# A change to a kernel

A Trainium2 kernel in raw Bass. Each change is traced through the code before it is run; then its result is given, and at the end why.

## The inputs

From the reference program:

~~~python
D_MODEL = 2048
BATCH = 1
SEQ = 256
DEPTH = 2
DEC_BATCH = 8
DEC_SEQ = 4
PAST_LEN = 2048
PAGE_SIZE = 128
EXPAND = 2
D_INNER = EXPAND * D_MODEL
N_AB = (DEPTH + 1) // 2
N_C = DEPTH // 2
CHUNK = 64
EPS = 1e-6
GLA_WIDTH = D_INNER // 2
GLA_HEADS = 4
GLA_DK = GLA_WIDTH // 2 // GLA_HEADS
GLA_DV = GLA_WIDTH // GLA_HEADS
GLA_QK = GLA_HEADS * GLA_DK
GLA_LOWRANK = 16
GLA_GATE_TEMP = 16.0
ML_WIDTH = D_INNER // 2
ML_HEADS = 4
ML_DK = ML_WIDTH // 2 // ML_HEADS
ML_DV = ML_WIDTH // ML_HEADS
ML_QK = ML_HEADS * ML_DK
ML_CONV = 4
AB_SPLITS = (GLA_QK, GLA_QK, GLA_WIDTH, GLA_WIDTH, GLA_LOWRANK,
             ML_QK, ML_QK, ML_WIDTH, ML_WIDTH, ML_WIDTH, ML_HEADS, ML_HEADS)
AB_IN = 2 * GLA_QK + 2 * GLA_WIDTH + GLA_LOWRANK + 2 * ML_QK + 3 * ML_WIDTH + 2 * ML_HEADS
SSD_HEAD_DIM = 64
SSD_HEADS = D_INNER // SSD_HEAD_DIM
SSD_GROUPS = 8
SSD_HPG = SSD_HEADS // SSD_GROUPS
SSD_STATE = 128
SSD_CONV = 4
SSD_CONV_DIM = D_INNER + 2 * SSD_GROUPS * SSD_STATE
~~~

The reference program's inputs, by name, type and shape:

~~~text
x_prompt: float32 [1, 256, 2048]
x_sample: float32 [8, 4, 2048]
state_gla: float32 [1, 8, 4, 256, 512]
state_mlstm_c: float32 [1, 8, 4, 256, 512]
state_mlstm_n: float32 [1, 8, 4, 256]
state_mlstm_m: float32 [1, 8, 4]
state_mlstm_conv: float32 [1, 8, 3, 2048]
state_ssm: float32 [1, 8, 64, 64, 128]
state_ssm_conv: float32 [1, 8, 3, 6144]
norm_ab: float32 [1, 2048]
w_in_ab: float32 [1, 2048, 14360]
gla_w_a2: float32 [1, 16, 1024]
gla_b_a: float32 [1, 1024]
gla_norm: float32 [1, 2048]
mlstm_conv_w: float32 [1, 4, 2048]
mlstm_conv_b: float32 [1, 2048]
mlstm_b_i: float32 [1, 4]
mlstm_b_f: float32 [1, 4]
mlstm_norm: float32 [1, 2048]
w_out_ab: float32 [1, 4096, 2048]
norm_c: float32 [1, 2048]
w_in_c: float32 [1, 2048, 10304]
ssd_conv_w: float32 [1, 4, 6144]
ssd_conv_b: float32 [1, 6144]
ssd_dt_bias: float32 [1, 64]
ssd_a_log: float32 [1, 64]
ssd_d: float32 [1, 64]
ssd_norm: float32 [1, 4096]
w_out_c: float32 [1, 4096, 2048]
final_norm: float32 [2048]
~~~

## The kernel

This version passes the check below. Parts that the changes do not touch are left out, as marked.

~~~python
from contextlib import ExitStack
import concourse.bass as bass
import numpy as np
from concourse import mybir
from concourse.alu_op_type import AluOpType as ALU
F32 = mybir.dt.float32
F32R = mybir.dt.float32r
U32 = mybir.dt.uint32
ACT = mybir.ActivationFunctionType
P = 128
D = 2048
TP, NB, TD = 256, 8, 4
TS = NB * TD
PAIR = 2 * TD
T = TP + TS
S0 = TP
KT = D // P
HD = 4
DK, DV = 256, 512
GW = 256
UK = 4
UNITS = 4
RAW = 4
EPS = 1e-6
CH = 64
SSD_H, SSD_P, SSD_N, SSD_G = 64, 64, 128, 8
CT = 48
C_NAB, C_NC, C_FN, C_GN, C_MN, C_BA, C_MCB = 0, 16, 32, 48, 64, 80, 88
C_MCW, C_SN, C_D = 128, 192, 224
C_SCW, C_SCB = 256, 512
def scw_col(tap):
    return C_SCW + (tap // 2) * 128 + (tap % 2) * CT
class Steps:
    def __init__(self, eng, sem):
        self.eng, self.sem, self.n = eng, sem, 0
    def then_wait(self, ins):
        ins.then_inc(self.sem, 1)
        self.n += 1
        self.eng.wait_ge(self.sem, self.n)
    def restart(self):
        self.eng.sem_clear(self.sem)
        self.n = 0
class Core:
    def __init__(self, nc, ctx):
        self.nc, self.ctx = nc, ctx
        sb, ps = self.sb, self.ps
        self.xn_hi = sb("xn_hi", [P, KT, T], F32R)
        self.xn_lo = sb("xn_lo", [P, KT, T], F32R)
        self.w_raw = sb("w_raw", [P, RAW, UK, GW])
        self.w_hi = sb("w_hi", [P, UNITS, UK, GW], F32R)
        self.w_lo = sb("w_lo", [P, UNITS, UK, GW], F32R)
# ... lines 52 to 56 left out
        self.pmask, self.pseg, self.pair = sb("placed_mask", [P, TS]), sb("placed_seg", [P, NB]), sb("pair_of_batch", [P, 2])
        self.fold = sb("fold", [P, TS])
        self.keep = sb("keep", [P, T])
        self.parT = sb("parT", [P, 640])
        self.bank = [ps(f"bank{i}", [P, 512]) for i in range(8)]
    def sb(self, name, shape, dt=F32, ctx=None):
        return (ctx or self.ctx).enter_context(self.nc.sbuf_tensor(name, shape, dt))
    def ps(self, name, shape):
# ... lines 65 to 75 stand in the diff
    act.activation(core.w_hi[:, j], core.w_raw[:, j % RAW], ACT.Copy).then_inc(ws["hi"], 1)
def split_lo_unit(dve, core, ws, quad, j):
    dve.wait_ge(ws["hi"], quad * UNITS + (j + 1))
    dve.tensor_tensor(core.w_lo[:, j], core.w_raw[:, j % RAW], core.w_hi[:, j].bitcast(F32),
                      ALU.subtract).then_inc(ws["split"], 1)
def project_unit(pe, core, ws, quad, j, hi, lo, kt0, banks, first, last):
    pe.wait_ge(ws["split"], quad * UNITS + (j + 1 + RAW))
    for m in range(2):
        for kk in range(UK):
            k = kt0 + UK * j + kk
            col = slice(P * m, P * m + P)
            f = first and j == 0 and kk == 0
            e = last and j == UNITS - 1 and kk == UK - 1
            pe.matmul(banks[m][:, 0:T], core.w_hi[:, j, kk, col], hi[:, k], start=f, stop=False)
# ... lines 90 to 95 stand in the diff
def split_lo(dve, core, ws, quad):
    for j in range(UNITS):
        split_lo_unit(dve, core, ws, quad, j)
def rsqrt_act(act, out, var, steps):
    steps.then_wait(act.activation(out, var, ACT.Ln))
    return act.activation(out, out, ACT.Exp, scale=-0.5)
def rsqrt_newton(dve, r, var, tmp, steps):
    steps.then_wait(dve.tensor_tensor(tmp, r, r, ALU.mult))
    steps.then_wait(dve.scalar_tensor_tensor(tmp, tmp, -0.5, var, ALU.mult, ALU.mult))
    return dve.scalar_tensor_tensor(r, tmp, 1.5, r, ALU.add, ALU.mult)
def samples(ap, width=TD):
    return ap.rearrange("p (b t) -> p b t", t=width)
def samples2(ap, width=TD):
    return ap.rearrange("p k (b t) -> p k b t", t=width)
class NormJob:
    def __init__(self, core, sem, tag, xT, wcol, sq, var, r, tmp, y=None):
        self.core, self.xT, self.wcol, self.y = core, xT, wcol, y
        self.sq, self.var, self.r, self.tmp = sq, var, r, tmp
        self.ready, self.squared, self.scaled, self.high, self.var_ok, self.r0, self.done, self.sq_free, self.total = (
            sem(f"{tag}_{n}") for n in "x_ready squared scaled high variance r_first normed sq_free total".split())
        self.root = sem(f"{tag}_root")
        self.stored = [sem(f"{tag}_x_stored{q}") for q in range(KT // 4)]
    def store(self, sp, dst, q):
        sp.wait_ge(self.ready, 4 * q + 4)
        sp.dma_start(dst[:, 4 * q:4 * q + 4], self.xT[:, 4 * q:4 * q + 4]).then_inc(self.stored[q], 16)
# ... lines 121 to 139 left out
    def vector_columns(self, dve, bank, steps):
        var, r = self.var[:, 0:6], self.r[:, 0:6]
        dve.wait_ge(self.total, 1)
        dve.tensor_scalar(var, bank[:, 0:6], 1.0 / D, EPS, ALU.mult, ALU.add).then_inc(self.var_ok, 1)
        dve.wait_ge(self.r0, 1)
        rsqrt_newton(dve, r, var, self.var[:, 16:22], steps).then_inc(self.root, 1)
# ... lines 146 to 148 left out
    def tensor_total(self, pe, bank):
        pe.wait_ge(self.sq_free, KT)
        pe.matmul(bank[:, 0:T], self.core.ones[:], self.tmp[:], start=True, stop=True).then_inc(self.total, 1)
    def scalar_r(self, act, steps, then=None):
        act.wait_ge(self.var_ok, 1)
        rsqrt_act(act, self.r[:], self.var[:], steps).then_inc(self.r0, 1)
        if then is not None:
            then()
        if self.y is None:
            for i in range(0, KT, 4):
                act.wait_ge(self.scaled, i // 4 + 1)
                act.activation(self.core.xn_hi[:, i:i + 4], self.xT[:, i:i + 4], ACT.Copy).then_inc(self.high, 1)
    def vector(self, dve, bank, steps, between=None):
# ... lines 162 to 182 left out
    def rest(self, dve, k):
        c = self.core
        dve.wait_ge(self.high, k // 4 + 1)
        dve.tensor_tensor(c.xn_lo[:, k:k + 4], self.xT[:, k:k + 4], c.xn_hi[:, k:k + 4].bitcast(F32), ALU.subtract
                          ).then_inc(self.done, 1)
def gate_product(pe, core, hi, lo, out, normed, done):
    for k in range(KT):
        if k % 4 == 0:
            pe.wait_ge(normed, k // 4 + 1)
        pe.matmul(out, hi[:, k], core.xn_hi[:, k], start=k == 0, stop=False)
        pe.matmul(out, hi[:, k], core.xn_lo[:, k], start=False, stop=False)
        ins = pe.matmul(out, lo[:, k], core.xn_hi[:, k], start=False, stop=k == KT - 1)
    ins.then_inc(done, 1)
def gate_weights(core, ctx):
    return [core.sb("gate_" + n, [P, KT, 96], d, ctx) for n, d in (("w", F32), ("w_hi", F32R), ("w_lo", F32R))]
def raw_high(act, core, xT, wcol, k):
    return act.activation(core.xn_hi[:, k], xT[:, k], ACT.Copy, scale=core.parT[:, wcol + k:wcol + k + 1])
def raw_low(dve, core, xT, wcol, k):
    return dve.scalar_tensor_tensor(core.xn_lo[:, k], xT[:, k], core.parT[:, wcol + k:wcol + k + 1],
                                    core.xn_hi[:, k].bitcast(F32), ALU.mult, ALU.subtract)
RAWQ = 2
def setup(nc, core, io, scr, ws, gw, first, r):
    with ExitStack() as tmp:
        sb = lambda n, s, d=F32: core.sb(n, s, d, tmp)
        sem = lambda n: nc.alloc_semaphore(name="su_" + n)
        xr = sb("x_rows", [P, 3, D])
        xT = sb("su_xT", [P, KT, T])
        par = sb("par_rows", [P, 5, P])
# ... lines 211 to 213 left out
        sq, var, t1 = sb("su_sq", [P, KT, T]), sb("su_var", [P, T]), sb("su_t", [P, T])
        x_in = [sem(f"x_in{q}") for q in range(4)]
        stored = [sem(f"x_stored{q}") for q in range(4)]
# ... lines 217 to 221 left out
        B = core.bank
# ... lines 223 to 239 left out
        def _(sp):
# ... lines 241 to 251 left out
            for quad in range(2, RAWQ + 2):
                for j in range(UNITS):
                    c0 = 2048 + (quad - 2) * GW if quad < 4 else 4096
# ... lines 255 to 307 left out
            dve.sem_inc(ws["split"], RAW)
# ... lines 309 to 353 left out
            act.sem_inc(ws["used"], UNITS)
# ... lines 355 to 399 left out
        def _(pe):
# ... lines 401 to 414 left out
            def total(half):
# ... lines 416 to 447 left out
    return dict(hist=sb("ml_history", [P, 16, 24]),
                acol=sb("ml_a_cols", [P, 3, 4]), dcol=sb("ml_decay_cols", [NB, 4]),
                nrow=sb("ml_n_rows", [NB, 4 * DK]), nT=sb("ml_nT", [P, 8, NB]), front=sb("proj_front", [P, 4, T]), root=sb("first_root", [P, T]))
# ... lines 451 to 453 left out
        self.core, self.io, self.out, self.scr, self.g = core, io, out, scr, g
# ... lines 455 to 476 left out
        out, scr, m = self.out, self.scr, self.m
# ... lines 478 to 485 left out
    def scalar(self, act, at, st):
        if at == (2, 0):
            act.wait_ge(self.fu_d, 1)
            st.then_wait(act.activation(self.fa[:], self.fr[:], ACT.Abs))
            st.then_wait(act.activation(self.fa[:], self.fa[:], ACT.Exp, scale=-1.0))
            act.activation(self.fa[:], self.fa[:], ACT.Ln, bias=1.0).then_inc(self.fl_d, 1)
        if at == (3, 0):
            act.wait_ge(self.u_d, 8)
            st.then_wait(act.activation(self.au[:], self.mn[:], ACT.Abs))
        if at == (3, 1):
            st.then_wait(act.activation(self.au[:], self.au[:], ACT.Exp, scale=-1.0))
            act.wait_ge(self.rows_d, 1)
            act.activation(self.dex[:], self.R[:, R_DEC:R_N], ACT.Exp).then_inc(self.dx_d, 1)
        if at == (3, 2):
            act.activation(self.au[:], self.au[:], ACT.Ln, bias=1.0).then_inc(self.sp_d, 1)
    def tensor(self, pe, at):
        core, B = self.core, self.core.bank
# ... lines 503 to 524 left out
        core, g, B = self.core, self.g, self.core.bank
# ... lines 526 to 576 left out
            dve.tensor_copy(g["hist"][:].rearrange("p t c -> p (t c)"), B[5][:, 0:384])
# ... lines 578 to 587 left out
def ab_mixers(nc, core, io, out, scr, g, ws):
    with ExitStack() as tmp:
        sb = lambda n, s, d=F32: core.sb(n, s, d, tmp)
        sem = lambda n: nc.alloc_semaphore(name="ab_" + n)
# ... lines 592 to 610 left out
        CP = 3 + TP + NB * 7
# ... lines 612 to 614 left out
        var, r, t1 = (sb(n, [P, T]) for n in ("var", "r", "t1"))
# ... lines 616 to 632 left out
        gw = sb("out_dt_w", [P, KT, 64])
        cqf = cq[:].rearrange("p m c -> p (m c)")
        op.place([cqf[:, c:c + 2 * T].rearrange("p (m t) -> p m t", t=T) for c in (0, 2 * T)] + [Ek[:], kf[:]], *bufs[:2])
        rest = OutRest(nc, core, sem, io, out, scr, op, gw, *bufs[2:], None)
        block = tmp.enter_context(nc.Block())
        B = core.bank
# ... lines 639 to 647 left out
        def turns(eng, written_out=False):
# ... lines 649 to 663 left out
        def load_head(sp, ml, h, q0, first=0):
# ... lines 665 to 1019 left out
            act.sem_inc(s["proj_free"], 4)
# ... lines 1021 to 1067 left out
        def v_gla_factors(dve, h, st):
# ... lines 1069 to 1071 left out
            prod = lambda c0, n, x: dve.tensor_tensor(DD[:, :, c0:c0 + n], DD[:, :, c0:c0 + n], x, ALU.mult)
# ... lines 1073 to 1098 left out
                    dve.tensor_copy(hv, g["hist"][:, bass.ds(h * 2 + (8 * k + m), 1), :].rearrange("p o (b t) -> p (o b) t", t=3))
# ... lines 1100 to 1157 left out
        def v_part(dve, slot, ml, h, H, st):
            if slot == 0:
# ... lines 1160 to 1176 left out
                c0 = C_MN if ml else C_GN
# ... lines 1178 to 1204 left out
                dve.tensor_scalar(var[:], B[6][:, 0:T], 1.0 / DV, EPS, ALU.mult, ALU.add).then_inc(s["var_ok"], 1)
# ... lines 1206 to 1297 left out
Q_OUT_AB, Q_SSD, Q_OUT_C = 56, 72, 112
OG = D // GW
class OutProj:
    def __init__(self, core, sem, io, scr, ws, last, par0):
        self.core, self.ws, self.last, self.par0 = core, ws, last, par0
        self.q0 = Q_OUT_C if last else Q_OUT_AB
        self.w = io["w_out_c" if last else "w_out_ab"][0].rearrange("(k p) c -> p k c", p=P)
        self.scr, self.x_src = scr, scr["x1T" if last else "x0T"]
        self.o_in = [sem(f"out_o_in{c}") for c in range(8)]
        self.o_high, self.o_split = sem("out_o_high"), sem("out_o_split")
        self.x_in = [sem(f"out_x_in{i}") for i in range(4)]
# ... lines 1309 to 1314 left out
        half, og = (n // OG, n % OG) if isinstance(n, int) else (1, n - OG)
        k = KT * half + UK * j
        load_unit(sp, self.core, self.ws, n + self.q0, j, self.w[:, k:k + UK, bass.ds(og * GW, GW)])
    def chunk(self, c):
        hi, lo = (self.core.xn_hi, self.core.xn_lo) if c < 4 else (self.o2_hi, self.o2_lo)
# ... lines 1320 to 1323 left out
    def high_o(self, act, c):
        hi, lo = self.chunk(c)
        act.wait_ge(self.o_in[c], 16)
        act.activation(hi, lo.bitcast(F32), ACT.Copy).then_inc(self.o_high, 1)
    def low_o(self, dve, c):
        hi, lo = self.chunk(c)
        dve.wait_ge(self.o_high, c + 1)
        dve.tensor_tensor(lo, lo.bitcast(F32), hi.bitcast(F32), ALU.subtract).then_inc(self.o_split, 1)
    def load_x(self, sp, og):
        if og >= 4:
            sp.wait_ge(self.x_out[og % 4], 16)
        sp.dma_start(self.slots[og % 4], self.x_src[:, 2 * og:2 * og + 2]).then_inc(self.x_in[og % 4], 16)
    def store_x(self, sp, og):
        sp.wait_ge(self.summed, og + 1)
        sp.dma_start(self.scr["xhT"][:, 2 * og:2 * og + 2], self.slots[og % 4]).then_inc(self.x_out[og % 4], 16)
    def project(self, pe, n, j):
        c = self.core
        hi, lo = (c.xn_hi, c.xn_lo) if isinstance(n, int) and n < OG else (self.o2_hi, self.o2_lo)
        if isinstance(n, int) and n % OG == 0:
            pe.wait_ge(self.o_split, j + 4 * (n // OG) + 1)
        par = (n + self.par0) % 2 if isinstance(n, int) else None
        project_unit(pe, c, self.ws, n + self.q0, j, hi, lo, 0, self.pairs[par], True, True)
    def add_half(self, dve, og):
        dve.wait_ge(self.ws["used"], (self.q0 + og + 2) * UNITS)
        dve.wait_ge(self.x_in[og % 4], 16 * (og // 4 + 1))
        x, pair = self.slots[og % 4], self.pairs[(og + self.par0) % 2]
# ... lines 1350 to 1355 stand in the diff
        self.last, self.q0, self.xT, self.sq = op.last, op.q0 + OG, xT, sq
# ... lines 1357 to 1366 stand in the diff
    def sync(self, sp):
        op, norm, io, out = self.op, self.norm, self.io, self.out
        for j in range(UNITS):
            op.load_weights(sp, OG + 1, j)
        op.store_x(sp, OG - 1)
# ... lines 1372 to 1374 left out
        if self.last:
            for f in range(4):
                for j in range(3):
                    n = 3 * f + j
                    sp.wait_ge(self.y_rows[n % 2], n // 2 + 1)
                    if j < 2:
                        sp.dma_start(out["y_p"][0, j * P:(j + 1) * P, f * 512:(f + 1) * 512], self.rows[:, n % self.RS]
                                     ).then_inc(self.saved[n % self.RS], 16)
                    else:
                        sp.dma_start(out["y_s"].rearrange("b t c -> (b t) c")[:, f * 512:(f + 1) * 512], self.rows[0:TS, n % self.RS]
                                     ).then_inc(self.saved[n % self.RS], 16)
            for i in range(self.RS):
                sp.wait_ge(self.saved[i], 16 * 12 // self.RS)
        else:
# ... lines 1389 to 1397 stand in the diff
        pool.dma_start(self.xT[:], self.scr["xhT"]).then_inc(self.x_in, 16)
        if self.gw is not None:
            pool.dma_start(self.gw[:], self.io["w_in_c"][0].rearrange("(k p) c -> p k c", p=P)[:, :, 10240:10304]).then_inc(self.gw_in, 16)
            pool.wait_ge(self.gw_in, 16)
    def t_group(self, pe, og, par):
        op = self.op
        if isinstance(og, int) and og < 2:
            pe.wait_ge(op.summed, OG - 1 + og)
        else:
            pe.wait_ge(self.norm.ready, og * 2 - 2)
        for j in range(UNITS):
            if isinstance(og, int) and og == 0:
                pe.wait_ge(op.o_split, 4 + j + 1)
            project_unit(pe, self.core, op.ws, og + self.q0, j, op.o2_hi, op.o2_lo, 0, op.pairs[(par + op.par0) % 2], True, True)
    def tensor(self, pe):
        core, norm = self.core, self.norm
        B = core.bank
        self.t_group(pe, 0, 0)
        self.t_group(pe, 1, 1)
        if self.last:
            for og in range(2, OG):
                self.t_group(pe, og, og % 2)
                if 4 <= og < OG - 1:
                    self.t_rows(pe, og - 4, 0, 4)
            self.t_rows(pe, 3, 0, 2)
# ... lines 1423 to 1434 stand in the diff
            n = 3 * f + j
            w_ = P if j < 2 else TS
# ... lines 1437 to 1443 left out
    def raw_rows(self, act, f):
        for j in range(3):
# ... lines 1446 to 1448 left out
            act.activation(self.rows[0:k, n], self.core.bank[5 + j][0:k, :], ACT.Copy).then_inc(self.raw, 1)
# ... lines 1450 to 1454 left out
    def rows_out(self, eng, scaled, n):
        k = P if n % 3 < 2 else TS
        if n < 9:
            eng.wait_ge(self.raw, n + 1)
            src = self.rows[0:k, n]
        else:
            eng.wait_ge(self.turned, n + 1)
            src = self.core.bank[5 + n % 3][0:k, :]
        scaled(self.rows[0:k, n], src, self.norm.r[0:k, 2 * (n % 3):2 * (n % 3) + 1]).then_inc(self.y_rows[n % 2], 1)
    def a_squares(self, act, tiles, n):
        norm = self.norm
        for i in range(2):
            if not (isinstance(n, int) and n < 4):
                act.wait_ge(norm.sq_free, n + i - 3)
            act.wait_ge(norm.ready, n + i + 1)
            slot = (n + i) % 4 if isinstance(n, int) else tiles[1] + i
            act.activation(self.sq[:, slot:slot + 1], self.xT[:, bass.ds(n + i, 1)], ACT.Square).then_inc(norm.squared, 1)
    def scalar(self, act):
        core, ws, q0, norm = self.core, self.op.ws, self.q0, self.norm
        st = Steps(act, self.act_s)
        if self.last:
            for og in range(OG):
                if og < OG - 1:
                    split_hi(act, core, ws, q0 + og + 1)
                self.a_squares(act, None, 2 * og)
                self.a_weigh(act, 2 * og)
                if 4 <= og < OG - 1:
                    self.raw_rows(act, og - 4)
            norm.scalar_columns(act, st)
            act.wait_ge(norm.root, 1)
# ... lines 1485 to 1504 stand in the diff
        for m in range(2):
            x = self.xT[:, bass.ds(og * 2 + m, 1)].rearrange("p o t -> p (o t)")
            dve.tensor_tensor(x, op.pairs[(par + op.par0) % 2][m][:, 0:T], x, ALU.add).then_inc(norm.ready, 1)
    def v_sums(self, dve, n, slot):
        for i in range(2):
            self.norm.vector_sum(dve, n + i, slot + i)
# ... lines 1511 to 1516 stand in the diff
                dve.wait_ge(self.x_in, 16)
            if og:
                self.v_sums(dve, 0, 0)
            self.v_group(dve, og, og)
        with dve.Fori(1, OG // 2 - 1) as pr:
            for par in range(2):
                split_lo(dve, core, ws, pr * 2 + (q0 + par + 1))
# ... lines 1524 to 1545 stand in the diff
    if skip:
        sb("skip", [P, skip // 4])
    xT, sq = sb("xT", [P, KT, T]), sb("sq", [P, 4, T])
    var, r, t1 = (sb(n, [P, T]) for n in ("var", "r", "t1"))
    return o2_hi, o2_lo, xT, sq, var, r, t1, (sb("rows", [P, 12, 512]) if last else None)
K_C0, K_C1, K_CS, K_C01, K_D0, K_D1, K_DS, K_W0, K_W1, K_ES, K_N = range(11)
def layer1_buffers(core, ctx):
    return dict(hist=core.sb("ssd_history", [P, CT, 24], F32, ctx), cols=core.sb("ssd_cols", [P, K_N, SSD_H], F32, ctx))
class Gates1:
    def __init__(self, core, sem, io, scr, g, ctx, gap):
        self.core, self.io, self.scr, self.g = core, io, scr, g
        sb = lambda n, s, d=F32: core.sb("g1_" + n, s, d, ctx)
        self.crow, self.par = sb("conv_rows", [24, 6144]), sb("params", [64, 8])
# ... lines 1559 to 1577 left out
    def scalar(self, act, k, st):
        if k == 0:
            act.wait_ge(self.s_in, 32)
            act.activation(self.par[:, 1:2], self.par[:, 1:2], ACT.Exp)
            act.wait_ge(self.u_d, 1)
            st.then_wait(act.activation(self.au[:], self.dt[:], ACT.Abs))
            st.then_wait(act.activation(self.au[:], self.au[:], ACT.Exp, scale=-1.0))
            act.activation(self.au[:], self.au[:], ACT.Ln, bias=1.0).then_inc(self.sp_d, 1)
        if k == 2:
            act.wait_ge(self.wx_d, 1)
            act.activation(self.wx[:], self.wx[:], ACT.Exp)
            act.activation(self.we[:, TS:2 * TS], self.we[:, TS:2 * TS], ACT.Exp).then_inc(self.wx_e, 1)
    def tensor(self, pe, k):
        core, B = self.core, self.core.bank
        if k == 3:
            pe.wait_ge(self.r_in, 16)
            for t in range(CT):
                i = pe.transpose(B[5 + t // 16][:, 24 * (t % 16):24 * (t % 16) + 24], self.crow[:, t * P:(t + 1) * P],
                                 core.ident[0:24, 0:24])
            i.then_inc(self.turned, 1)
        if k == 5:
            pe.wait_ge(self.pad_d, 1)
            pe.wait_ge(self.hist, 1)
            for n in range(K_N):
# ... lines 1602 to 1618 stand in the diff
            st.then_wait(dve.tensor_scalar(c[:], dt[:], par[:, 1:2], None, ALU.mult))
            st.then_wait(dve.tensor_tensor_scan(c[:], keep2[:], c[:], 0.0, ALU.mult, ALU.add))
            dve.tensor_scalar(au[:], c[:], -1.0, None, ALU.mult).then_inc(self.nc_d, 1)
            dve.tensor_scalar(we[:, TS:2 * TS], c[:, S0:T], -1.0, None, ALU.mult)
            st.then_wait(dve.tensor_tensor(tot[:, 0:1], c[:, P - 1:P], c[:, TP - 1:TP], ALU.add))
# ... lines 1624 to 1642 left out
                ins = dve.tensor_copy(g["hist"][:, 16 * i:16 * i + 16].rearrange("p t c -> p (t c)"), B[5 + i][:, 0:384])
# ... lines 1644 to 1648 left out
def ssd_mixer(nc, core, io, out, scr, g, ws):
    with ExitStack() as tmp:
        sb = lambda n, s, d=F32: core.sb("ssd_" + n, s, d, tmp)
        sem = lambda n: nc.alloc_semaphore(name="ssd_" + n)
        CP = 3 + TP + NB * 7
# ... lines 1654 to 1667 left out
        xp, cy, cth = (sb(n, [P, 6, CP]) for n in ("conv_in", "conv_out", "conv_tanh"))
# ... lines 1669 to 1675 left out
        var, r, t1 = (sb(n, [P, T]) for n in ("var", "r", "t1"))
        pst = sb("prompt_state", [P, 4, P])
        tail = sb("tail", [P, 6, 27])
        tailr = stT[:].rearrange("p s c -> p (s c)")[0:27, 0:768]
        cw, cc, wn, dd = sb("conv_w", [P, 6, 5]), sb("cols_cur", [P, K_N, 8]), sb("norm_w", [P, 4]), sb("d_cur", [P, 4])
# ... lines 1681 to 1687 stand in the diff
        tmp.close()
        with ExitStack() as over:
            g1 = Gates1(core, sem, io, scr, g, over, ahead)
        op = OutProj(core, sem, io, scr, ws, True, 1)
# ... lines 1692 to 1694 left out
        rest = OutRest(nc, core, sem, io, out, scr, op, None, *bufs[2:], rows)
        block = tmp.enter_context(nc.Block())
        B = core.bank
        pairs = [(B[0], B[1]), (B[2], B[3])]
        wv = io["w_in_c"][0].rearrange("(k p) c -> p k c", p=P)
        NG, SL = SSD_G, 5
# ... lines 1701 to 1721 left out
            b, n = at(job, G)
            eng.wait_ge(full[b], n + 1)
            return B[4 + b]
# ... lines 1725 to 1730 stand in the diff
                for gg in range(1, NG):
                    yield gg, gg - 1
            else:
                with eng.Fori(1, NG - 1) as gg:
                    yield gg, gg - 1
                yield NG - 1, NG - 2
# ... lines 1737 to 1753 stand in the diff
        @block.sync
        def _(sp):
            g1.sync(sp)
# ... lines 1757 to 1759 left out
            for n in range(OG + 1):
                for j in range(UNITS):
                    if n == 1:
                        sp.wait_ge(ws["used"], Q_OUT_C * UNITS + (j + 1))
# ... lines 1764 to 1961 left out
        def t_out(pe, G):
            t_step(pe, 0, G)
            for i in range(OG):
                if i < 2:
                    pe.wait_ge(s["proj_free"], NG * SL + i - 1)
# ... lines 1967 to 1972 left out
            rest.tensor(pe)
        @block.tensor
        def _(pe):
            for gg, G in turns(pe, True):
# ... lines 1977 to 1986 stand in the diff
                            t_step(pe, 0, G)
                        if gg is not None and i == 0 and j == 0 and G is not None:
# ... lines 1989 to 1996 stand in the diff
                            t_step(pe, 4 * i + j, G)
        def left_over(gg, k):
            return isinstance(gg, int) and gg == NG - 1 and k == 19
        def a_evac(act, gg, i):
# ... lines 2001 to 2006 stand in the diff
                bk = pairs[i % 2][m]
                if i < 3:
                    act.activation(xp[:, 2 * i + m, 3:3 + TP], bk[:, 0:TP], ACT.Copy)
                    ins = act.activation(samples(xp[:, 2 * i + m, 3 + TP:], 7)[:, :, 3:7], samples(bk[:, S0:T]), ACT.Copy)
                else:
                    ins = act.activation(z[:, 2 * i - 6 + m], bk[:, 0:T], ACT.Copy)
            ins.then_inc(s["proj_free"], 1)
        def a_step(act, k, G, st):
            if k == 1:
                bk = wait_full(act, "stack", G)
                act.activation(xw3[:], bk[0:96, :], ACT.Copy)
                act.activation(xsr[96:128], bk[96:128, :], ACT.Copy).then_inc(free[at("stack", 0)[0]], 1)
            if k == 2:
                bk = wait_full(act, "brow", G)
                act.activation(brow[:].rearrange("p j n -> p (j n)"), bk[:, 0:256], ACT.Copy).then_inc(s["brow"], 1)
# ... lines 2022 to 2084 left out
        def _(act):
            st = Steps(act, s["act"])
            for gg, G in turns(act):
                st.restart()
# ... lines 2089 to 2104 stand in the diff
                            a_step(act, 4 * i + j, G, st)
                        if gg is not None:
                            a_prep(act, 4 * i + j, gg, st)
        def v_prep(dve, k, gg, st):
            parts = ((slice(0, 4), gg * 4, 4), (slice(4, 5), gg + 32, 1), (slice(5, 6), gg + 40, 1))
            if k == 8:
                dve.wait_ge(s["conv_in_used"], gg + 1)
                for t, t0, n in parts:
                    hv = samples2(xp[:, t, 3 + TP:], 7)[:, :, :, 0:3]
                    dve.tensor_copy(hv, samples2(g["hist"][:, bass.ds(t0, n), :], 3))
                    for tap in range(5):
                        c0 = scw_col(tap) if tap < 4 else C_SCB
# ... lines 2117 to 2137 left out
            if k == 17:
# ... lines 2139 to 2149 left out
                hi = stack[:].bitcast(F32R)
# ... lines 2151 to 2255 left out
        def v_out(dve, G, st):
# ... lines 2257 to 2262 left out
            for i in range(OG):
                for j in range(UNITS):
# ... lines 2265 to 2267 left out
                    if i == OG - 1:
                        op.low_o(dve, 4 + j)
                op.add_half(dve, i)
            rest.vector(dve)
# ... lines 2272 to 2296 stand in the diff
                                dve.memset(xsr[0:96], 0.0)
# ... lines 2298 to 2304 stand in the diff
        core = Core(nc, ctx)
        scr = {n: nc.dram_tensor(f"scr_{n}", s, F32).ap() for n, s in
               (("x0T", [P, KT, T]), ("x1T", [P, KT, T]), ("xhT", [P, KT, T]), ("oT", [P, 32, T]), ("gcum", [P, 8, T]), ("ml_rows", [4, R_N]),
                ("negc", [SSD_H, T]), ("we", [SSD_H, 2 * TS]))}
        ws = weight_sems(lambda n: ctx.enter_context(nc.semaphore(n)), "all")
        with ExitStack() as layer:
            g = layer0_buffers(core, layer)
            with ExitStack() as early:
                gw = gate_weights(core, early)
# ... lines 2314 to 2330 left out
def kernel(**inputs):
# ... lines 2332 to 2335 left out
    for name in _INS:
        a = np.ascontiguousarray(inputs[name])
        arrays[f"in_{name}"] = a
        io[name] = nc.dram_tensor(f"in_{name}", a.shape, mybir.dt.from_np(a.dtype), kind="ExternalInput").ap()
# ... lines 2340 to 2343 left out
~~~

## The check

Each version is built for the chip and then run in the instruction-level simulator with its race detector on. The run must end, and the outputs must be finite and agree with the reference within bounds. A version can fail by a data race, a semaphore race, a deadlock, NaN or inf, wrong values, a read of memory that it has not written, or a refusal by the build. The simulator fills memory that was never written with NaN and refuses most reads of bytes that still belong to an earlier tile.

## Change 1, to the kernel above

~~~diff
--- before.py
+++ after.py
@@ -65,11 +65,19 @@
         return self.ctx.enter_context(self.nc.psum_tensor(name, shape, F32))
 def weight_sems(sem, tag):
     return dict(arrived=[sem(f"{tag}_w_arrived{j}") for j in range(RAW)], hi=sem(f"{tag}_w_hi"),
-                split=sem(f"{tag}_w_split"), used=sem(f"{tag}_w_used"), turns=sem(f"{tag}_w_turns"))
+                split=sem(f"{tag}_w_split"), used=sem(f"{tag}_w_used"), turns=sem(f"{tag}_w_turns"),
+                pair=[sem(f"{tag}_w_pair{j}") for j in range(RAW)])
 def load_unit(sp, core, ws, quad, j, src):
     sp.wait_ge(ws["split"], quad * UNITS + (j + 1))
     sp.sem_inc(ws["turns"], 1)
     sp.dma_start(core.w_raw[:, j % RAW], src).then_inc(ws["arrived"][j % RAW], 16)
+def load_pair_unit(sp, core, ws, quad, j, srcs):
+    sp.wait_ge(ws["split"], quad * UNITS + (j + 1))
+    sp.sem_inc(ws["turns"], 1)
+    for t, arrived in ((0, ws["pair"][j % RAW]), (1, ws["arrived"][j % RAW])):
+        sp.dma_start(core.w_raw[:, j % RAW, :, t * P:(t + 1) * P], srcs[t]).then_inc(arrived, 16)
+def pair_arrived(act, ws, gg, j):
+    act.wait_ge(ws["pair"][j % RAW], gg * (16 * UNITS // RAW) + 16 * (j // RAW + 1))
 def split_hi_unit(act, core, ws, quad, j):
     act.wait_ge(ws["arrived"][j % RAW], quad * (16 * UNITS // RAW) + 16 * (j // RAW + 1))
     act.wait_ge(ws["used"], quad * UNITS + (j + 1))
@@ -90,6 +98,30 @@
             pe.matmul(banks[m][:, 0:T], core.w_hi[:, j, kk, col], lo[:, k], start=False, stop=False)
             ins = pe.matmul(banks[m][:, 0:T], core.w_lo[:, j, kk, col], hi[:, k], start=False, stop=e)
     ins.then_inc(ws["used"], 1)
+def project_last(pe, core, ws, quad, hi, lo, banks, tile_used):
+    j = UNITS - 1
+    pe.wait_ge(ws["split"], quad * UNITS + (j + 1 + RAW))
+    for kk in range(UK):
+        k = UK * j + kk
+        for m in range(2):
+            col = slice(P * m, P * m + P)
+            pe.matmul(banks[m][:, 0:T], core.w_hi[:, j, kk, col], hi[:, k], start=False, stop=False)
+            pe.matmul(banks[m][:, 0:T], core.w_hi[:, j, kk, col], lo[:, k], start=False, stop=False)
+            ins = pe.matmul(banks[m][:, 0:T], core.w_lo[:, j, kk, col], hi[:, k], start=False, stop=kk == UK - 1)
+        ins.then_inc(tile_used if kk < UK - 1 else ws["used"], 1)
+def swap_high_last(act, core, ws, quad, xT, tile_used, high):
+    for kk in range(UK):
+        k = KT - UK + kk
+        if kk < UK - 1:
+            act.wait_ge(tile_used, kk + 1)
+        else:
+            act.wait_ge(ws["used"], (quad + 2) * UNITS)
+        act.activation(core.xn_hi[:, k], xT[:, k], ACT.Copy).then_inc(high, 1)
+def swap_low_last(dve, core, xT, high, normed):
+    for kk in range(UK):
+        k = KT - UK + kk
+        dve.wait_ge(high, UNITS + kk)
+        dve.tensor_tensor(core.xn_lo[:, k], xT[:, k], core.xn_hi[:, k].bitcast(F32), ALU.subtract).then_inc(normed, 1)
 def split_hi(act, core, ws, quad):
     for j in range(UNITS):
         split_hi_unit(act, core, ws, quad, j)
@@ -1350,6 +1382,8 @@
         for m in range(2):
             ins = dve.tensor_tensor(x[:, m], pair[m][:, 0:T], x[:, m], ALU.add)
         ins.then_inc(self.summed, 1)
+def raw_banks(core):
+    return [(core.bank[6], core.bank[7]), (core.bank[2], core.bank[3])]
 class OutRest:
     def __init__(self, nc, core, sem, io, out, scr, op, gw, xT, sq, var, r, t1, rows):
         self.nc, self.core, self.io, self.out, self.scr, self.op, self.gw = nc, core, io, out, scr, op, gw
@@ -1357,10 +1391,11 @@
         self.rows = rows
         self.RS = 12
         self.weighed, self.raw = sem("rest_weighed"), sem("rest_raw_rows")
-        self.saved = [sem(f"rest_saved{i}") for i in range(self.RS)]
+        self.saved = [sem(f"rest_saved{i}") for i in range(self.RS)] if self.last else []
         self.x_in, self.dve_s, self.act_s, self.turned = (sem("rest_" + n) for n in "x_in dve act turned".split())
         self.y_rows = [sem("rest_y_rows_vector"), sem("rest_y_rows_scalar")]
         self.gw_in, self.gw_hi, self.gw_lo, self.prod = (sem("rest_" + n) for n in "gate_w_in gate_w_hi gate_w_lo product".split())
+        self.raw_hi, self.raw_lo, self.tile_used = (sem("rest_" + n) for n in "raw_high raw_low tile_used".split())
         self.wh, self.wl = (x[:].rearrange("p k t -> p (k t)")[:, 0:KT * 64].rearrange("p (k c) -> p k c", c=64)
                             for x in (op.o2_hi, op.o2_lo))
         self.norm = NormJob(core, sem, "rest_norm", xT, C_FN if self.last else C_NC, sq, var, r, t1, xT if self.last else None)
@@ -1389,9 +1424,14 @@
             for q in range(3):
                 norm.store(sp, self.scr["x1T"], q)
             wc = io["w_in_c"][0].rearrange("(k p) c -> p k c", p=P)
+            for i in range(2):
+                for j in range(UNITS):
+                    c0 = 4096 + GW * i
+                    load_unit(sp, self.core, op.ws, Q_SSD + i, j, wc[:, UK * j:UK * j + UK, c0:c0 + GW])
+            norm.store(sp, self.scr["x1T"], 3)
             for j in range(UNITS):
-                load_unit(sp, self.core, op.ws, Q_SSD, j, wc[:, UK * j:UK * j + UK, 4096:4096 + GW])
-            norm.store(sp, self.scr["x1T"], 3)
+                k = slice(UK * j, UK * j + UK)
+                load_pair_unit(sp, self.core, op.ws, Q_SSD + 2, j, [wc[:, k, c0:c0 + P] for c0 in (8192, 9216)])
     def gpsimd(self, pool):
         for i in range(4):
             pool.wait_ge(self.op.x_out[i], 32)
@@ -1423,12 +1463,21 @@
             norm.tensor_columns(pe, B[4])
             self.t_rows(pe, 3, 2, 4)
         else:
-            with pe.Fori(1, OG // 2) as pr:
-                self.t_group(pe, pr * 2, 0)
-                self.t_group(pe, pr * 2 + 1, 1)
-            norm.tensor_total(pe, B[4])
+            for og in range(2, OG):
+                self.t_group(pe, og, og % 2)
+            for j in range(UNITS):
+                self.t_raw(pe, 0, j)
+                if j == 1:
+                    norm.tensor_total(pe, B[5])
             pe.wait_ge(self.gw_lo, 1)
-            gate_product(pe, core, self.wh, self.wl, B[4][0:64, 0:T], norm.done, self.prod)
+            gate_product(pe, core, self.wh, self.wl, B[4][0:64, 0:T], self.raw_lo, self.prod)
+            for j in range(UNITS - 1):
+                self.t_raw(pe, 1, j)
+            project_last(pe, core, self.op.ws, Q_SSD + 1, core.xn_hi, core.xn_lo, raw_banks(core)[1], self.tile_used)
+    def t_raw(self, pe, n, j):
+        core = self.core
+        pe.wait_ge(self.raw_lo, UK * j + UK)
+        project_unit(pe, core, self.op.ws, Q_SSD + n, j, core.xn_hi, core.xn_lo, 0, raw_banks(core)[n], True, True)
     def t_rows(self, pe, f, m0, m1):
         core = self.core
         for j in range(3):
@@ -1485,20 +1534,30 @@
             for n in range(1, 12, 2):
                 self.rows_out(act, lambda o, i, r: act.activation(o, i, ACT.Copy, scale=r), n)
             return
-        for og in range(2):
+        for og in range(OG):
             split_hi(act, core, ws, q0 + og + 1)
+            for k in (2 * og, 2 * og + 1):
+                act.wait_ge(norm.ready, k + 1)
+                raw_high(act, core, self.xT, C_NC, k).then_inc(self.raw_hi, 1)
             self.a_squares(act, None, 2 * og)
-        with act.Fori(1, OG // 2 - 1) as pr:
-            for par in range(2):
-                split_hi(act, core, ws, pr * 2 + (q0 + par + 1))
-                self.a_squares(act, (None, 2 * par), pr * 4 + 2 * par)
-        for og in (OG - 2, OG - 1):
-            split_hi(act, core, ws, q0 + og + 1)
-            self.a_squares(act, None, 2 * og)
+        quad = Q_SSD + 1
         act.wait_ge(self.gw_in, 16)
         act.wait_ge(ws["used"], (q0 + OG + 1) * UNITS)
         act.activation(self.wh, self.gw[:], ACT.Copy).then_inc(self.gw_hi, 1)
-        norm.scalar_r(act, st)
+        split_hi_unit(act, core, ws, quad, 0)
+        split_hi_unit(act, core, ws, quad, 1)
+        act.wait_ge(norm.var_ok, 1)
+        rsqrt_act(act, norm.r[:], norm.var[:], st).then_inc(norm.r0, 1)
+        split_hi_unit(act, core, ws, quad, 2)
+        split_hi_unit(act, core, ws, quad, 3)
+        for c in range(UNITS - 1):
+            act.wait_ge(norm.scaled, c + 1)
+            act.wait_ge(ws["used"], (quad + 1) * UNITS + c + 1)
+            act.activation(core.xn_hi[:, 4 * c:4 * c + 4], self.xT[:, 4 * c:4 * c + 4], ACT.Copy).then_inc(norm.high, 1)
+            pair_arrived(act, ws, 0, c)
+            split_hi_unit(act, core, ws, quad + 1, c)
+        act.wait_ge(norm.scaled, UNITS)
+        swap_high_last(act, core, ws, quad, self.xT, self.tile_used, norm.high)
     def v_group(self, dve, og, par):
         op, norm = self.op, self.norm
         dve.wait_ge(op.ws["used"], og * UNITS + (self.q0 + 2) * UNITS)
@@ -1511,6 +1570,12 @@
     def vector(self, dve):
         core, ws, q0, norm = self.core, self.op.ws, self.q0, self.norm
         st = Steps(dve, self.dve_s)
+        if self.last:
+            self.v_last(dve, st)
+        else:
+            self.v_first(dve, st)
+    def v_last(self, dve, st):
+        core, ws, q0, norm = self.core, self.op.ws, self.q0, self.norm
         for og in range(2):
             split_lo(dve, core, ws, q0 + og + 1)
             if og == 0:
@@ -1524,22 +1589,56 @@
                 self.v_sums(dve, pr * 4 + (2 * par - 2), 2 - 2 * par)
                 self.v_group(dve, pr * 2 + par, par)
         for og in (OG - 2, OG - 1):
-            if not (self.last and og == OG - 1):
+            if og < OG - 1:
                 split_lo(dve, core, ws, q0 + og + 1)
             self.v_sums(dve, 2 * og - 2, 2 - 2 * (og % 2))
             self.v_group(dve, og, og % 2)
         self.v_sums(dve, KT - 2, 2)
-        if self.last:
-            norm.vector_columns(dve, core.bank[4], st)
-            dve.wait_ge(norm.root, 1)
-            for n in range(0, 12, 2):
-                self.rows_out(dve, lambda o, i, r: dve.tensor_scalar(o, i, r, None, ALU.mult), n)
-            return
-        def gate_low():
-            dve.wait_ge(self.gw_hi, 1)
-            dve.tensor_tensor(self.wl, self.gw[:], self.wh.bitcast(F32), ALU.subtract).then_inc(self.gw_lo, 1)
-        norm.vector(dve, core.bank[4], st, gate_low)
-        dve.wait_ge(norm.done, KT // 4)
+        norm.vector_columns(dve, core.bank[4], st)
+        dve.wait_ge(norm.root, 1)
+        for n in range(0, 12, 2):
+            self.rows_out(dve, lambda o, i, r: dve.tensor_scalar(o, i, r, None, ALU.mult), n)
+    def v_raw(self, dve, og):
+        for k in (2 * og, 2 * og + 1):
+            dve.wait_ge(self.raw_hi, k + 1)
+            raw_low(dve, self.core, self.xT, C_NC, k).then_inc(self.raw_lo, 1)
+    def v_first(self, dve, st):
+        core, ws, q0, norm = self.core, self.op.ws, self.q0, self.norm
+        for og in range(OG):
+            for j in range(UNITS - 1 if og == OG - 1 else UNITS):
+                split_lo_unit(dve, core, ws, q0 + og + 1, j)
+            if og == 0:
+                dve.wait_ge(self.x_in, 16)
+            else:
+                self.v_sums(dve, 2 * og - 2, 2 - 2 * (og % 2))
+                self.v_raw(dve, og - 1)
+            self.v_group(dve, og, og % 2)
+        split_lo_unit(dve, core, ws, Q_SSD, UNITS - 1)
+        self.v_raw(dve, OG - 1)
+        self.v_sums(dve, KT - 2, 2)
+        dve.wait_ge(self.gw_hi, 1)
+        dve.tensor_tensor(self.wl, self.gw[:], self.wh.bitcast(F32), ALU.subtract).then_inc(self.gw_lo, 1)
+        quad = Q_SSD + 1
+        split_lo_unit(dve, core, ws, quad, 0)
+        split_lo_unit(dve, core, ws, quad, 1)
+        dve.wait_ge(norm.total, 1)
+        dve.tensor_scalar(norm.var[:], core.bank[5][:, 0:T], 1.0 / D, EPS, ALU.mult, ALU.add).then_inc(norm.var_ok, 1)
+        dve.wait_ge(norm.r0, 1)
+        st.then_wait(rsqrt_newton(dve, norm.r[:], norm.var[:], norm.tmp[:], st))
+        dve.tensor_copy(core.bank[5][:, 0:T], norm.r[:])
+        split_lo_unit(dve, core, ws, quad, 2)
+        split_lo_unit(dve, core, ws, quad, 3)
+        for c in range(UNITS):
+            dve.wait_ge(norm.stored[c], 16)
+            for k in range(4 * c, 4 * c + 4):
+                w = core.parT[:, C_NC + k:C_NC + k + 1]
+                ins = dve.scalar_tensor_tensor(self.xT[:, k], self.xT[:, k], w, norm.r[:], ALU.mult, ALU.mult)
+            ins.then_inc(norm.scaled, 1)
+        for c in range(UNITS - 1):
+            norm.rest(dve, 4 * c)
+            split_lo_unit(dve, core, ws, quad + 1, c)
+        swap_low_last(dve, core, self.xT, norm.high, norm.done)
+        dve.wait_ge(norm.done, UNITS - 1 + UK)
 def rest_buffers(core, tag, ctx, last, skip):
     sb = lambda n, s, d=F32: core.sb(f"{tag}_{n}", s, d, ctx)
     o2_hi, o2_lo = sb("o_hi", [P, KT, T], F32R), sb("o_lo", [P, KT, T], F32R)
@@ -1602,17 +1701,18 @@
                 i = pe.transpose(B[5 + n // 8][:, 64 * (n % 8):64 * (n % 8) + 64], self.pad[:, n * P:(n + 1) * P],
                                  core.ident[0:64, 0:64])
             i.then_inc(self.turned, 1)
-    def vector(self, dve, k, st):
+    def vector(self, dve, k, st, root=None):
         core, g, B = self.core, self.g, self.core.bank
         par, dt, au, c, keep2, wx = self.par, self.dt, self.au, self.c, self.keep2, self.wx
         pad, we, tot = self.pad, self.we, self.tot
         cs = samples(c[:, S0:T])
         if k is None:
+            st.then_wait(dve.tensor_tensor(dt[:], B[4][0:64, 0:T], root[0:64], ALU.mult))
+            dve.wait_ge(self.s_in, 32)
+            dve.tensor_scalar(dt[:], dt[:], par[:, 0:1], None, ALU.add).then_inc(self.u_d, 1)
             dve.memset(pad[:], 0.0)
             st.then_wait(dve.tensor_copy(keep2[:], core.keep[0:64]))
             dve.memset(keep2[:, P:P + 1], 0.0)
-            dve.wait_ge(self.s_in, 32)
-            dve.tensor_scalar(dt[:], B[4][0:64, 0:T], par[:, 0:1], None, ALU.add).then_inc(self.u_d, 1)
         if k == 1:
             dve.wait_ge(self.sp_d, 1)
             st.then_wait(dve.scalar_tensor_tensor(dt[:], dt[:], 0.0, au[:], ALU.max, ALU.add))
@@ -1681,7 +1781,6 @@
         s = {n: sem(n) for n in ("proj_free conv_in_used conv tanh prep stacks nb_in args exps decays we_in we_used "
                                  "st_used brow xsd tanh_z zg gated squared o_ready o_stored r_first pst_out pst_stored "
                                  "tails tail_out upd dve act pool_w decayed sq_sum").split()}
-        b_arrived = [sem(f"b_arrived{j}") for j in range(RAW)]
         full = [sem(f"bank{4 + i}_full") for i in range(4)]
         free = [sem(f"bank{4 + i}_free") for i in range(4)]
         st_in, st_out = [sem(f"state_in{i}") for i in range(2)], [sem(f"state_out{i}") for i in range(2)]
@@ -1725,6 +1824,7 @@
         def fill(job):
             return B[4 + at(job, 0)[0]], full[at(job, 0)[0]]
         TAIL_STEPS = (14, 16)
+        TURN_1 = {9: 3, 12: 5}
         def turns(eng, written_out=False):
             yield 0, None
             if written_out:
@@ -1737,17 +1837,14 @@
             yield None, NG - 1
         def load_group(sp, gg):
             for i in range(SL):
-                if isinstance(gg, int) and gg == 0 and i == 0:
+                if isinstance(gg, int) and gg == 0 and i < 3:
                     continue
                 for j in range(UNITS):
                     k = slice(UK * j, UK * j + UK)
                     quad = gg * SL + (Q_SSD + i)
                     if i == 2:
                         srcs = [wv[:, k, bass.ds(gg * P + (8192 + 1024 * t), P)] for t in range(2)]
-                        sp.wait_ge(ws["split"], quad * UNITS + (j + 1))
-                        sp.sem_inc(ws["turns"], 1)
-                        for t, arrived in ((0, b_arrived[j % RAW]), (1, ws["arrived"][j % RAW])):
-                            sp.dma_start(core.w_raw[:, j % RAW, :, t * P:(t + 1) * P], srcs[t]).then_inc(arrived, 16)
+                        load_pair_unit(sp, core, ws, quad, j, srcs)
                     else:
                         c0 = (4096, 4096 + GW, None, 0, GW)[i]
                         load_unit(sp, core, ws, quad, j, wv[:, k, bass.ds(gg * 512 + c0, GW)])
@@ -1977,10 +2074,10 @@
                 if gg is None:
                     t_out(pe, G)
                     continue
-                for i in range(SL):
+                for i in range(2 if G is None else 0, SL):
                     if gg is not None:
                         n = gg * SL + (i - 1)
-                        if i > 1 or (i == 1 and G is not None):
+                        if i > 2 or (i > 0 and G is not None):
                             pe.wait_ge(s["proj_free"], n)
                     for j in range(UNITS):
                         if G is not None and i == 0 and j == 0:
@@ -1989,8 +2086,10 @@
                             pe.wait_ge(s["proj_free"], gg * SL)
                         if gg is not None:
                             project_unit(pe, core, ws, gg * SL + (Q_SSD + i), j, core.xn_hi, core.xn_lo, 0, pairs[i % 2], True, True)
-                            if G is None:
-                                g1.tensor(pe, 4 * i + j)
+                            if G is None and 4 * i + j in TURN_1:
+                                if 4 * i + j == 9:
+                                    pe.wait_ge(s["proj_free"], 1)
+                                g1.tensor(pe, TURN_1[4 * i + j])
                             if 4 * i + j in TAIL_STEPS:
                                 t_tail(pe, TAIL_STEPS.index(4 * i + j), gg)
                         if G is not None and i + j > 0:
@@ -2001,6 +2100,8 @@
             act.wait_ge(ws["used"], gg * (SL * UNITS) + (Q_SSD + i + 2) * UNITS)
             if i == 0:
                 act.wait_ge(s["conv_in_used"], gg + 1)
+            if i == 2 and isinstance(gg, int) and gg == 0:
+                act.wait_ge(s["proj_free"], 2)
             if i == 3:
                 act.wait_ge(s["zg"], gg)
             for m in range(2):
@@ -2089,16 +2190,20 @@
                 if gg is None:
                     a_out(act, G, st)
                     continue
-                for i in range(SL):
+                if G is None:
+                    pair_arrived(act, ws, 0, UNITS - 1)
+                    split_hi_unit(act, core, ws, Q_SSD + 2, UNITS - 1)
+                    g1.scalar(act, 0, st)
+                for i in range(2 if G is None else 0, SL):
                     for j in range(UNITS):
                         if G is not None and i == 0 and j == 0:
                             a_step(act, 0, G, st)
                         if gg is not None:
                             if i == 1:
-                                act.wait_ge(b_arrived[j % RAW], gg * (16 * UNITS // RAW) + 16 * (j // RAW + 1))
+                                pair_arrived(act, ws, gg, j)
                             split_hi_unit(act, core, ws, gg * SL + (Q_SSD + i + 1), j)
-                            if G is None:
-                                g1.scalar(act, 4 * i + j, st)
+                            if G is None and 4 * i + j == 9:
+                                g1.scalar(act, 2, st)
                             if j == UNITS - 1:
                                 a_evac(act, gg, i)
                         if G is not None and i + j > 0 and not left_over(gg, 4 * i + j):
@@ -2272,25 +2377,37 @@
         @block.vector
         def _(dve):
             st = Steps(dve, s["dve"])
+            st.then_wait(dve.tensor_copy(r[:], B[5][:, 0:T]))
+            g1.vector(dve, None, st, r)
+            split_lo_unit(dve, core, ws, Q_SSD + 2, UNITS - 1)
+            for i in range(2):
+                for m in range(2):
+                    bk = raw_banks(core)[i][m]
+                    dve.tensor_tensor(xp[:, 2 * i + m, 3:3 + TP], bk[:, 0:TP], r[:, 0:TP], ALU.mult)
+                    ins = dve.tensor_tensor(samples(xp[:, 2 * i + m, 3 + TP:], 7)[:, :, 3:7], samples(bk[:, S0:T]),
+                                            samples(r[:, S0:T]), ALU.mult)
+                ins.then_inc(s["proj_free"], 1)
             dve.memset(cwide[:], 0.0)
             st.then_wait(dve.memset(xp[:, :, 0:3], 0.0))
             dve.sem_inc(s["conv_in_used"], 1)
             for gg, G in turns(dve):
-                st.restart()
+                if G is not None:
+                    st.restart()
                 if gg is None:
                     v_out(dve, G, st)
                     continue
-                if G is None:
-                    g1.vector(dve, None, st)
-                for i in range(SL):
+                for i in range(2 if G is None else 0, SL):
                     for j in range(UNITS):
                         if G is not None and i == 0 and j == 0:
                             v_step(dve, 0, G, st)
+                        if G is None and (i, j) == (2, 0):
+                            g1.vector(dve, 1, st)
                         if gg is not None:
                             split_lo_unit(dve, core, ws, gg * SL + (Q_SSD + i + 1), j)
                         if G is None:
-                            g1.vector(dve, 4 * i + j, st)
-                            if 4 * i + j == 6:
+                            for k in {9: (2, 3), 10: (4,), 13: (6,)}.get(4 * i + j, ()):
+                                g1.vector(dve, k, st)
+                            if 4 * i + j == 13:
                                 dve.wait_ge(g1.done, 1)
                                 dve.memset(cbm[0:96, 384:416], 0.0)
                                 dve.memset(PP[0:96, :, 384:416], 0.0)
@@ -2298,7 +2415,11 @@
                         if G is not None and i + j > 0 and not left_over(gg, 4 * i + j):
                             v_step(dve, 4 * i + j, G, st)
                         if gg is not None:
-                            v_prep(dve, 4 * i + j, gg, st)
+                            if G is None and 4 * i + j == 11:
+                                dve.wait_ge(g1.hist, 1)
+                                v_prep(dve, 8, gg, st)
+                            if G is not None or 4 * i + j > 11:
+                                v_prep(dve, 4 * i + j, gg, st)
 def program(nc, io, out):
     with ExitStack() as ctx:
         ctx.enter_context(nc.allow_non_contiguous_dma(reason="a few columns of gates"))
~~~

### Trace

1. The hunks, in order.
 - `weight_sems` gains four `pair` semaphores. `load_pair_unit` and `pair_arrived` replace the inline `b_arrived` code.
 - `project_last`, `swap_high_last` and `swap_low_last` handle the last K unit tile by tile, with `tile_used`, `high` and `normed`.
 - `raw_banks` gives (6,7) and (2,3). `OutRest` gains `raw_hi`, `raw_lo` and `tile_used`, and drops 12 `saved` semaphores in the first layer.
 - `sync` loads quads 72 and 73, stores quarter 3, then loads pair quad 74.
 - `tensor`, `scalar` and `v_first` project quads 72 and 73 from unnormalised xn, put the total in bank 5 and leave r there.
 - `Gates1.vector(None)` multiplies by `root`.
 - In the mixer, group 0 starts at i = 2, DVE evacuates the raw banks, and the `g1` steps move to 8..13.

2. Semaphore scale. Q_SSD = 72 and `self.q0` = 56 + 8 = 64. `used` starts at 4, so quad q is finished at 4(q+2)-4 = 4q+8-4, or 4 + 4(q+1). Quad 71 ends at 292, and `(q0 + OG + 1) * UNITS` = 73·4 = 292, so `wh` (an alias of o2_hi) is written after its last reader.

3. The first pass over og. DVE at og splits quad 65+og, sums tiles 2og-2 and 2og-1, runs `v_raw(og-1)`, then `v_group(og)`. ACT at og splits the same quad, waits `ready` 2og+1 and 2og+2, weighs, then squares.
 - og = 0: `raw_high` overwrites xn_hi[0]. Does the first half-projection still read it? `ready` 1 follows v_group(0), which waits for `used` = 66·4 = 264, so quad 64 is finished and quads 56..63 before it.
 - og = 4: the squares of tile 8 wait for `sq_free` 5. DVE's v_sums(4) at og = 3 brought it to 6, so there is no cycle.
 - og = 7: DVE splits only units 0..2 of quad 72, runs v_group(7), then unit 3. No unit is missing or doubled.

4. Could SP starve this? Stores 0..2 wait for `ready` 4, 8 and 12, and 12 comes from v_group(5), which needs no quad 72 data. Loading (73,3) waits for `split` 73·4+4 = 296, which (72,3) supplies through the initial RAW of 4. DVE reaches (72,3) before it waits on `stored[3]`. Store 3 is therefore issued, and the pair loads then need only the splits of quad 73.

5. PE order: t_raw(0,0), t_raw(0,1), total into bank 5, t_raw(0,2), t_raw(0,3), gate product, quad 73.
 - `raw_lo` reaches 16 only after v_group(7), and t_raw(0,3) waits for 16. Writing banks 2 and 3 therefore comes after the last read of any out-projection pair. The gate product's weaker waits of 1..4 are already covered.
 - The total waits for `sq_free` 16, from v_sums(14), which needs neither PE's later units nor r. ACT's units (73,0) and (73,1) need `used` 293 and 294, which t_raw(0,0) and (0,1) give before the total. `var_ok`, then `r0`, follow.

6. Is xn overwritten under quad 73? For c = 0..2 ACT waits `(quad + 1) * UNITS + c + 1` = 297..299. Quad 73 unit c brings `used` to 4 + 292 + c + 1, the same number, and that unit is the last reader of tiles 4c..4c+3. For tiles 12, 13 and 14 the wait is `tile_used` 1, 2, 3, placed on the m = 1 matmul; for 15 it is `used` 300. The Trainium skill says matmuls start and complete in program order, so these counts cover the earlier matmuls too.

7. The last swap's counts: `high` is 3 after the loop, so tile kk is ready at 4+kk, matching `UNITS + kk`. `normed` totals 3 + 4 = 7, matching `UNITS - 1 + UK`. In-place scaling of xT waits for `stored[c]`; its square and weighing readers finished through `squared` and `raw_hi`.

8. Pair data. `pair[j]` is 16 after quad 74 and `arrived[j]` has its usual step. ACT waits for both before `split_hi_unit` on units 0..2, and the mixer does it for unit 3. Group gg uses 16(gg+1), so the later count continues unbroken.

9. New operands. DVE writes r to bank 5 in fp32, a legal PSUM write. `B[4] * root` and `bk * r` each take one PSUM input, within the limit of one PSUM tensor input that the Trainium skill gives for VectorE. The weights by column and the r factor give the same normalised result, since quads 72 and 73 and the gate product receive r afterwards.

10. The mixer's banks. PE's i = 2 uses (0,1). i = 3 uses (2,3) and waits `proj_free` 2, after DVE's second evacuation. i = 4 waits 3. ACT's first increment follows its own wait for 2, so DVE and ACT increments cannot be confused. Group 1 waits for 5 = 2 + 3. Step 9's transposes write banks 5, 6 and 7 after `proj_free` 1; r was copied from bank 5, and banks 6 and 7 read, before that increment.

11. Gate-step order. `u_d` comes before DVE's split of (74,3) and before ACT's `scalar(0)` returns. `vector(1)` precedes split (75,0). At step 9 ACT gives `wx_e` after split (75,1). Step 10 reads the transposes of PE step 9. PE step 12 waits for `hist`, and DVE reads its result at 13. No printed wait forms a cycle.

12. A suspicion: `g1.done` moved from step 6 to 13, while `v_prep(8)` runs at 11 and `v_prep(12)` at 12. Could they read columns not yet made, or write over gate buffers? The printed part of `v_prep(8)` needs history, and `dve.wait_ge(g1.hist, 1)` guards it. The overlap layout, `r`'s place in it, the rest of `v_prep`, and the bank of `t_tail` at step 14 are left out. They support no finding.

13. `st.restart` is skipped for group 0, where the count continues from the preamble; every `then_wait` waits, so the later clear meets no outstanding increment.

14. Nothing printed breaks an order or a count. The riskiest new access is the in-place replacement of raw xn under quad 73, closed by the `used` wait of 297..299 and by `act.wait_ge(tile_used, kk + 1)`. The remaining doubt is the unseen overlay of the gate buffers and the tail step's bank. The forecast is a pass.

Verdict before the run: it passes the check (chance of passing: 73 in 100).

### Result

The version passed the check. It also gave the right result on a Trainium2 chip.

## Why change 1 passed

A near version failed with a data race:

~~~text
RaceCondition: Single-core race (core 0)
READ(ssd_history) without proper synchronization with prior op WRITE(ssd_history) which is DVE instruction #1298, but this READ is only synchronized with DVE instructions through #1286.
Prior Instruction I-22489 : DVE TensorCopy wait:S[ssd_g1_turned]>=1 out=[dt.float32@ssd_history_set:[[1152, 128], [1, 384]]] in=[dt.float32@bank5_set:[[512, 128], [1, 384]]] 
Current Instruction I-22495 : DVE TensorCopy wait:S[ssd_conv_in_used]>=1 out=[dt.float32@ssd_conv_in_set+259:[[1890, 128], [315, 4], [7, 8], [1, 3]]] in=[dt.float32@ssd_history_set:[[1152, 128], [1, 96]]] 
~~~

From that version to this one:

~~~diff
--- before.py
+++ after.py
@@ -2417,4 +2417,5 @@
                         if gg is not None:
                             if G is None and 4 * i + j == 11:
+                                dve.wait_ge(g1.hist, 1)
                                 v_prep(dve, 8, gg, st)
                             if G is not None or 4 * i + j > 11:
~~~

The place that could most easily have broken is DVE reading `g["hist"]` for group 0. `g1.vector(dve, 4, st)` writes it at step 10 with three copies out of banks 5 to 7. At step 11 `v_prep(dve, 8, gg, st)` copies it into `xp`. `dve.wait_ge(g1.hist, 1)` stands between them.

The near version lacks only that line. Its message names the pair: I-22489 writes `ssd_history` (DVE #1298), and I-22495 reads its first 96 elements while synchronised only through #1286. Its one printed wait, `ssd_conv_in_used` at 1, says nothing about the history.

In the kernel before the change, the write stood at step 4, the read at step 8, and `dve.wait_ge(g1.done, 1)` at step 6; the change moves that wait to step 13, behind the read. The increments of `hist` and `done`, and the test of `k` over the history copies, are left out, so the exact step of the write and the exact reach of the two waits are likely rather than shown.

The deciding rule comes from the message and from the Trainium skill's VectorE page: program order on DVE does not make a read after a write safe, and a semaphore wait does. That page also says one intervening DVE op removed the stale read it measured. Whether the near version would read stale bytes on a chip is not run.

The trace in hindsight. The forecast was right. Step 12 decided it: it asked about `g1.done` moving from 6 to 13 and closed the history read with `dve.wait_ge(g1.hist, 1)`, though without stating the same-engine rule; step 14 ranked another access as riskiest.

Step 2 is false at "4(q+2)-4 = 4q+8-4": quad q ends at 4(q+2) = 4q+8, and its 292 for quad 71 is right. Step 1 is false at "the g1 steps move to 8..13": `g1.vector(dve, None, st, r)` and `g1.scalar(act, 0, st)` run before step 8.

Step 5 speaks of out-projection pairs whose list is left out. The overlay and tail-bank doubts of step 12 are settled by the result.

To carry over. When a change moves a wait later on DVE, list each read it used to cover, same-engine reads included, and check that another wait that covers the write, or an explicit drain, still stands between the write and that read.
